# A change to a kernel

A Trainium2 kernel in raw Bass. Each change is traced through the code before it is run; then its result is given, and at the end why.

## The inputs

From the reference program:

~~~python
D_MODEL = 1024
BATCH = 1
SEQ = 128
DEPTH = 2
DEC_BATCH = 1
DEC_SEQ = 256
PAST_LEN = 128
GRID_W = 64
EPS = 1e-6
ATT_HEADS = 8
ATT_KV_HEADS = 2
HEAD_DIM = 64
ATT_GROUP = ATT_HEADS // ATT_KV_HEADS
ATT_W = ATT_HEADS * HEAD_DIM
KV_W = ATT_KV_HEADS * HEAD_DIM
ATT_COLS = ATT_W + 2 * KV_W
WINDOW = 128
BLK = 128
ROPE_BASE = 10000.0
RW_HEADS = 4
RW_HD = 64
RW_W = RW_HEADS * RW_HD
RW_W_RANK = 32
RW_A_RANK = 32
RW_G_RANK = 64
RW_COLS = 3 * RW_W + RW_W_RANK + RW_A_RANK + RW_G_RANK
RW_DECAY_SCALE = 0.606531
RW_GN_EPS = 64e-5
SSD_HEADS = 4
SSD_HD = 64
SSD_W = SSD_HEADS * SSD_HD
SSD_GROUPS = 2
SSD_STATE = 64
SSD_CONV_K = 3
SSD_CONV_DIM = SSD_W + 2 * SSD_GROUPS * SSD_STATE
SSD_CHUNK = 128
SSD_COLS = SSD_W + SSD_CONV_DIM + SSD_HEADS
IN_COLS = ATT_COLS + RW_COLS + SSD_COLS
MIX_W = ATT_W + RW_W + SSD_W
N_EXPERTS = 16
N_GROUPS = 4
EXP_PER_GROUP = N_EXPERTS // N_GROUPS
TOP_K = 2
D_FF = 256
MOE_BLK = 128
kernel_name = 'hybrid_diffusion_prefix_trunk_step'
~~~

The reference program's inputs, by name, type and shape:

~~~text
x_prompt: float32 [1, 128, 1024]
x_sample: float32 [1, 256, 1024]
cache_k: float32 [1, 2, 128, 2, 64]
cache_v: float32 [1, 2, 128, 2, 64]
state_rwkv: float32 [1, 2, 2, 4, 64, 64]
state_ssd: float32 [1, 2, 2, 4, 64, 64]
c: float32 [1, 1024]
c_ctx: float32 [1024]
w_mod: float32 [2, 1024, 6144]
b_mod: float32 [2, 6144]
norm1_w: float32 [2, 1024]
norm2_w: float32 [2, 1024]
w_in: float32 [2, 1024, 2436]
w_out: float32 [2, 1024, 1024]
q_norm_w: float32 [2, 64]
k_norm_w: float32 [2, 64]
attn_sink: float32 [2, 8]
rw_mu: float32 [2, 2, 896]
rw_w0: float32 [2, 2, 256]
rw_w_up: float32 [2, 2, 32, 256]
rw_a0: float32 [2, 2, 256]
rw_a_up: float32 [2, 2, 32, 256]
rw_g_up: float32 [2, 64, 256]
rw_k_k: float32 [2, 256]
rw_k_a: float32 [2, 256]
rw_r_k: float32 [2, 4, 64]
rw_ln_w: float32 [2, 256]
rw_ln_b: float32 [2, 256]
ssd_conv_w: float32 [2, 3, 512]
ssd_conv_b: float32 [2, 512]
ssd_dt_bias: float32 [2, 2, 4]
ssd_a_log: float32 [2, 2, 4]
ssd_d: float32 [2, 4]
ssd_norm_w: float32 [2, 256]
router_w: float32 [1024, 16]
router_bias: float32 [16]
exp_gate: float32 [2, 16, 1024, 256]
exp_up: float32 [2, 16, 1024, 256]
exp_down: float32 [2, 16, 256, 1024]
~~~

## The kernel

This version passes the check below. Parts that the changes do not touch are left out, as marked.

~~~python
import concourse.bass as bass
from concourse import mybir
from contextlib import ExitStack
DEPTH = 2
P = 128
D = 1024
KT = D // P
TILES = 3
COL = [0, P + 1, 2 * P + 1]
W = 3 * P + 1
LAT = COL[1]
SEGMENTS = [(0, 0, P), (1, LAT, W)]
# ... lines 13 to 19 left out
U_PLACE = {c: n for n, c in enumerate(U_ORDER)}
DT_ROWS = 64
EXPERTS = 16
GROUPS = 4
EXPERT_ITEMS = 3
TOP_K = 2
SLOT = 64
BLOCKS = (TILES * P * TOP_K - EXPERTS) // SLOT + EXPERTS
MORE = BLOCKS - EXPERTS
ITEM = 2048
GATHERED = 4
MOD_ITEMS, IN_ITEMS, OUT_ITEMS = 24, 10, 4
DENSE_ITEMS = MOD_ITEMS + IN_ITEMS + OUT_ITEMS
LAYER_ITEMS = DENSE_ITEMS + EXPERTS * EXPERT_ITEMS
SLOTS = 5
MOD_CHUNKS = 12
MOD_PLACES = ["start", "norm1", "sc0", "sc2", "pv1", "pv2", "ssd", "ys", "norm2", "rows", "tail"]
MOD_AT = {(0, "start"): 2, (0, "norm1"): 2, (0, "sc0"): 1, (0, "sc2"): 1, (0, "pv1"): 1, (0, "pv2"): 1,
          (0, "ssd"): 1, (0, "ys"): 1, (0, "norm2"): 1, (0, "rows"): 1, (0, "tail"): 2,
# ... lines 39 to 42 left out
def modulation_schedule():
    queue = [(l, c) for l in range(DEPTH) for c in range(MOD_CHUNKS)]
# ... lines 45 to 52 left out
def modulation_steps(l, place):
    out, pending = [], []
    for at in [(m, x) for m in range(DEPTH) for x in MOD_PLACES]:
        steps = [("modT", *chunk) for chunk in pending]
        pending = []
        for chunk in MOD_SCHEDULE[at]:
            steps.append(("mod", *chunk))
            steps += [("modT", *x) for x in pending]
            pending = [chunk]
        if at[1] == "norm1":
            steps += [("modT", *x) for x in pending]
# ... lines 64 to 77 left out
def batch_of(q, d):
    return RW_BATCHES.index((chunk_of(q, d) // 2, d))
# ... lines 80 to 85 left out
def rw_order():
# ... lines 87 to 89 left out
    for first in (0, 2, 4):
        extra = behind[first]
        for n, step in enumerate(RW_STEPS):
# ... lines 93 to 113 left out
CONST_COLS, CONST_N = columns([
# ... lines 115 to 117 left out
    ("router", 256), ("rbias", 16), ("ones", 128), ("block", MORE), ("slot", GATHERED * SLOT), ("bmod0", 48), ("bmod1", 48),
    ("n1_0", 8), ("n1_1", 8), ("n2_0", 8), ("n2_1", 8), ("eps", 1), ("eps_kk", 1), ("eps_gn", 1)])
def psum_plan():
# ... lines 121 to 123 left out
    def fill(l, place):
        for step in modulation_steps(l, place):
            g("a" if step[0] == "mod" else "v", *step)
    for l in range(DEPTH):
        fill(l, "start")
        g("a", "ms", l, 1)
        fill(l, "norm1")
# ... lines 131 to 150 left out
        for step, t in ATT_STEPS:
            if step == "scores":
                for i in range(8 if t else 2):
                    g("a", "sc", l, t, i)
                if t != 1:
                    fill(l, f"sc{t}")
            else:
# ... lines 158 to 161 left out
                if t:
                    fill(l, f"pv{t}")
# ... lines 164 to 205 left out
        fill(l, "ssd")
# ... lines 207 to 215 left out
        fill(l, "ys")
# ... lines 217 to 223 left out
        fill(l, "norm2")
# ... lines 225 to 231 left out
        fill(l, "rows")
        for k in range(KT // 2):
            g("a", "xp", l, k)
        g("v", "gu", l, 0)
        for b in range(EXPERTS):
            if b + 1 < EXPERTS:
                g("v", "gu", l, b + 1)
            g("v", "hT", l, b)
            if b + 2 >= GATHERED:
                g("a", "xb", l, b + 2)
            g("v", "down", l, b)
        for b in range(EXPERTS, BLOCKS):
            g("v", "gu", l, b)
            if b + 2 < BLOCKS:
                g("a", "xb", l, b + 2)
            g("v", "hT", l, b)
            g("v", "down", l, b)
        fill(l, "tail")
# ... lines 250 to 253 left out
def weight_stream(plan):
    out = []
    for key, _ in plan:
# ... lines 257 to 263 left out
        elif kind == "gu":
            out += [(("expert", l, rest[0], i), key) for i in range(2)]
        elif kind == "down":
            out.append((("expert", l, rest[0], 2), key))
# ... lines 268 to 270 left out
HOMES = [("ring", i) for i in range(SLOTS)] + [("u", i) for i in range(U_HOMES)] \
    + [("arena", i) for i in range(ARENA_HOMES)] + [("sq", 0), ("hT", 0)]
def homes_of(stream, plan):
    order_of = {key: n for n, (key, _) in enumerate(plan)}
    last, number = [None] * len(HOMES), [0] * len(HOMES)
    home, before, count, early = [], [], [], set()
    was_lent = False
    for n, (where, _) in enumerate(stream):
        kind = where[0]
        wide = kind == "expert" and where[2] < EXPERTS
        at = order_of[stream[n][1]]
# ... lines 282 to 286 left out
        if n and wide and stream[n - 1][0][0] != "expert":
            for i in range(SLOTS, len(HOMES)):
                last[i] = None
        used = lambda i: (-1, i) if last[i] is None else (order_of[stream[last[i]][1]], last[i])
        extra = [i for i in range(SLOTS, len(HOMES)) if wide and last[i] is None]
        i = extra[0] if extra else min(range(len(HOMES) if wide else KEPT if lent else SLOTS), key=used)
        number[i] += 1
        home.append(i)
# ... lines 295 to 300 left out
    for n, (where, _) in enumerate(stream):
        if n not in early:
            loads.append(n)
        after = []
        nxt = stream[n + 1][0] if n + 1 < len(stream) else None
        if where[0] == "fixed" and where[2] == MOD_ITEMS + IN_ITEMS + OUT_ITEMS - 1:
            l, after = where[1], ["u", "arena"]
        if nxt is not None and nxt[0] == "expert" and where[0] == "fixed":
            l, after = nxt[1], after + ["sq", "hT"]
        loads += [m for m in sorted(early) if after and stream[m][0][1] == l and HOMES[home[m]][0] in after]
    assert sorted(loads) == list(range(len(stream)))
    return home, before, count, loads
def program(nc, a):
# ... lines 314 to 318 left out
    with ctx:
# ... lines 320 to 356 left out
        x_slots = nc.dram_tensor("x_slots", (BLOCKS * SLOT, D), fp32, kind="Internal").ap()
        y_slots = nc.dram_tensor("y_slots", (BLOCKS * SLOT, D), fp32, kind="Internal").ap()
# ... lines 359 to 380 left out
        S = [[carve(rw, 4, 64) for _ in range(2)] for _ in range(2)]
# ... lines 382 to 397 left out
        diag = [carve(lent, 8, P) for _ in range(2)]
        att_cols = carve(lent, 3 * 64)
        v_tm = y_rw.rearrange("p k n -> p (k n)")[:, 0:TILES * P].rearrange("p (t n) -> p t n", t=TILES)
        tail = [u_flat, 0, 13 * (W + 2)]
        probsT = carve(tail, 3, 8, P)
        tail[1] = tail[2] - 4 * W
        assert tail[1] >= 3 * 8 * P
        conv = carve(tail, 4, W)
        rw2 = [arena, reuse, AREN]
        tail = [u_flat, 0, 13 * (W + 2)]
        spare = [tmp, 0, 2 * W]
        g4 = [carve(rw2, 4, 4, 64) for _ in RW_BATCHES]
# ... lines 410 to 417 left out
        power = [carve(tail, 2, 4, 64) for _ in range(2)]
        x_sol = carve(tail, 4, 64)
        inv = [carve(tail, 4, 64) for _ in range(2)]
        invT = [carve(tail, 4, 64) for _ in RW_BATCHES]
        cross = [carve(spare, 4, 64) for _ in range(2)]
        r_values = [carve(tail, 4, 64) for _ in range(CHUNKS)]
# ... lines 424 to 445 left out
        hid = [carve(mo, P) for _ in range(2)]
        hidT = [carve(mo, P) for _ in range(2)]
        xb = [carve(mo, D) for _ in range(2)]
        xbT = carve(mo, GATHERED, KT, SLOT)
        ye = [carve(mo, 512) for _ in range(2)]
        arena_homes = [carve(mo, ITEM) for _ in range(ARENA_HOMES)]
# ... lines 452 to 459 left out
        picks_2 = carve(mo2, TILES, GATHERED * SLOT)
        picks = carve(mo2, TILES, GATHERED * SLOT)
# ... lines 462 to 475 left out
            return ap.broadcast_to(shape)
        plan = psum_plan()
        stream = weight_stream(plan)
        home, item_before, item_count, load_order = homes_of(stream, plan)
        index = {key: n for n, (key, _) in enumerate(plan)}
        read_no = {}
        count = {"a": 0, "v": 0}
        for key, consumer in plan:
            count[consumer] += 1
            read_no[key] = count[consumer]
        psum_filled = sem("psum_filled")
        psum_read = {"a": sem("psum_read_by_scalar"), "v": sem("psum_read_by_vector")}
        opened = [0]
        released = {"a": 0, "v": 0}
        def open_bank(pe, *key):
            n = index[key]
            assert n == opened[0], (key, plan[opened[0]])
            opened[0] += 1
            if n >= 8:
                old, consumer = plan[n - 8]
                pe.wait_ge(psum_read[consumer], read_no[old])
            return banks[n % 8]
        def filled(eng, *key):
            eng.wait_ge(psum_filled, index[key] + 1)
            return banks[index[key] % 8]
        def read(*key):
            consumer = plan[index[key]][1]
            released[consumer] += 1
            assert read_no[key] == released[consumer], key
            return psum_read[consumer]
        def taken(eng, *key):
            eng.wait_ge(psum_read[plan[index[key]][1]], read_no[key])
        def blocks_used(eng, l):
# ... lines 509 to 515 stand in the diff
            first, end = block_groups(l, b)
            before = reads_before(consumer, first)
            n = reads_before(consumer, end) - before
            if n:
                eng.wait_ge(psum_read[consumer], before)
                eng.nop().then_inc(psum_read[consumer], n)
        item_ready = [sem(f"weights_ready_{name}{i}") for name, i in HOMES]
        consts_loaded = sem("consts_loaded")
        cond_loaded = sem("cond_loaded")
        x_loaded = sem("x_loaded")
        small_loaded = sem("small_loaded")
        out_written = sem("out_written")
        gaps_cleared = sem("gaps_cleared")
        cond_ready = sem("cond_ready")
        scond_cleared = sem("scond_cleared")
        xsq_ready = sem("xsq_ready")
        h_scaled = sem("h_scaled")
        h_ready = sem("h_ready")
        qk_sq_ready = sem("qk_sq_ready")
        qn_ready = sem("qn_ready")
        rope_ready = sem("rope_ready")
        shifted_ready = sem("shifted_ready")
        probs_ready = sem("probs_ready")
        kv_copied = sem("kv_copied")
        lora_in_ready = sem("lora_in_ready")
        rw_values_ready = sem("rw_values_ready")
        lora_ready = sem("lora_ready")
        kk_sq_ready = sem("kk_sq_ready")
        bonus_in_ready = sem("bonus_in_ready")
        decay_arg_ready = sem("decay_arg_ready")
        kb_exp_ready = sem("kb_exp_ready")
        ar_exp_ready = sem("ar_exp_ready")
        factors_ready = sem("factors_ready")
        state_ready = sem("state_ready")
# ... lines 550 to 570 left out
        gate_ready = sem("gate_ready")
        blocks_ready = sem("blocks_ready")
        picks_ready = sem("picks_ready")
        scattered = sem("scattered")
        xb_loaded = [sem(f"xb_loaded{i}") for i in range(2)]
        more_xb_loaded = [[sem(f"xb_loaded_{l}_{b}") for b in range(EXPERTS + 2, BLOCKS)] for l in range(DEPTH)]
        y_written = [sem(f"y_written{i}") for i in range(2)]
        more_y_written = [[sem(f"y_written_{l}_{b}") for b in range(EXPERTS, BLOCKS)] for l in range(DEPTH)]
        def wait_stored(eng, l, b):
            if b < EXPERTS:
                eng.wait_ge(y_written[b % 2], 32 * (l * (EXPERTS // 2) + b // 2 + 1))
            else:
                eng.wait_ge(more_y_written[l][b - EXPERTS], 32)
        y_gathered = [sem(f"y_gathered{t}") for t in range(TILES)]
        y_summed = sem("y_summed")
        chain_v = sem("vector_chain")
        chain_a = sem("scalar_chain")
        block = ctx.enter_context(nc.Block())
        @block.sync
        def _(sp):
            sp.dma_start(cond[:, :], a["cond"][:, :]).then_inc(cond_loaded, 16)
            def home_free(l, n):
                name, i = HOMES[home[n]]
                if item_before[n] is not None:
                    filled(sp, *stream[item_before[n]][1])
                elif name == "u":
                    sp.wait_ge(gated_sq_ready, l + 1)
                elif name == "arena" or name == "ring" and n >= SLOTS:
                    sp.wait_ge(mix_ready, l + 1)
                elif name == "sq":
                    filled(sp, "ms", l, 2)
                elif name == "hT":
                    filled(sp, "hm", l, TILES - 1, 1)
            def stage_of(n):
                return int(index[stream[n][1]] > index["yt", 0, TILES - 1, 1])
# ... lines 606 to 622 stand in the diff
                if m == 2:
                    sp.dma_start(consts[:, :], a["consts"][:, :]).then_inc(consts_loaded, 16)
                if m == 4:
                    sp.dma_start(xT, shaped(a["x"][:, :], KT, W)).then_inc(x_loaded, 16)
                    sp.dma_start(small[:, :], a["small"][0]).then_inc(small_loaded, 16)
                if kind == "expert":
                    b, j = where[2:]
                    if b == EXPERTS // 2 and j == 0 and l < DEPTH - 1:
                        sp.wait_ge(mix_ready, l + 1)
# ... lines 632 to 641 stand in the diff
                    load_item(stage_of(n), n, a["weights"][l * LAYER_ITEMS + where[2]])
        @block.gpsimd
        def _(pool):
            pool.wait_ge(zeros_set, 1)
            filled(pool, "u", 0, 3)
            pool.dma_start(x_slots.rearrange("(b p) c -> p b c", p=SLOT),
                           bc(o_flat[0:SLOT, 0:D], 1, BLOCKS)).then_inc(slots_cleared, 16)
            pool.dma_start(y_slots[EXPERTS * SLOT:, :].rearrange("(b p) c -> p b c", p=SLOT),
                           bc(o_flat[0:SLOT, 0:D], 1, BLOCKS - EXPERTS)).then_inc(slots_cleared, 16)
            for l in range(DEPTH):
                pool.wait_ge(kv_copied, 2 * (l + 1))
                pool.dma_start(a["new_k"][l], new_k[l][:, :]).then_inc(out_written, 16)
                pool.dma_start(a["new_v"][l], new_v[l][:, :]).then_inc(out_written, 16)
                taken(pool, "st", l, CONTEXT_STEPS - 1, 1)
                pool.dma_start(shaped(a["new_rw"][l], 4, 64), state_rw[l]).then_inc(out_written, 16)
                taken(pool, "hst", l, 1)
                pool.dma_start(shaped(a["new_ssd"][l], 4, 64), state_ssd[l]).then_inc(out_written, 16)
                pool.wait_ge(slots_cleared, 32)
                pool.wait_ge(rows_ready, l + 1)
                taken(pool, "hm", l, TILES - 1, 1)
                for k in range(2):
                    for t in range(TILES):
                        c = k * TILES + t
                        pool.indirect_dma_start(x_slots, bass.IndirectOffsetOnAxis(rows[:, c:c + 1], 0),
                                                h_tm[:, t, :], None).then_inc(scattered, 16)
                used = blocks_used(pool, l)
                def load_tokens(b):
                    if b >= GATHERED + 2:
                        taken(pool, "xb", l, b - 2)
                    loaded = xb_loaded[b % 2] if b < EXPERTS + 2 else more_xb_loaded[l][b - EXPERTS - 2]
                    pool.dma_start(xb[b % 2][0:SLOT, :], x_slots[b * SLOT:(b + 1) * SLOT, :]).then_inc(loaded, 16)
                pool.wait_ge(scattered, 6 * 16 * (l + 1))
                for b in range(GATHERED, GATHERED + 2):
                    load_tokens(b)
                def store_block(b):
                    taken(pool, "down", l, b)
                    done = y_written[b % 2] if b < EXPERTS else more_y_written[l][b - EXPERTS]
                    for k in range(2):
# ... lines 680 to 698 stand in the diff
                        pool.indirect_dma_start(y[:, t, :], None, y_slots,
                                                bass.IndirectOffsetOnAxis(rows[:, c:c + 1], 0))\
                            .then_inc(y_gathered[t], 16)
            taken(pool, "yt", DEPTH - 1, TILES - 1, 1)
            pool.dma_start(shaped(a["y"][:, :], KT, W), xT).then_inc(out_written, 16)
            pool.wait_ge(out_written, 16 * (4 * DEPTH + 1))
        HALVES = (slice(0, 64), slice(64, P))
        @block.tensor
        def _(pe):
            items = [0]
            def next_item():
                n = items[0]
                pe.wait_ge(item_ready[home[n]], 16 * item_count[n])
                items[0] += 1
                return home_at[home[n]]
            def mm(out, lhsT, rhs, start=True, stop=True):
                return nc.tensor.matmul(out, lhsT, rhs, start=start, stop=stop, skip_group_check=True)
            def tr(out, in_, n=P):
                return nc.tensor.transpose(out, in_, C("ident")[0:n, 0:n])
            def mean_square(l, which):
                bank = open_bank(pe, "ms", l, which)
                for k in range(KT):
                    pe.wait_ge(xsq_ready, KT * (2 * l + which - 1) + k + 1)
                    last = mm(bank[:, 0:W], C("ones"), sq[:, k, :], k == 0, k == KT - 1)
                last.then_inc(psum_filled, 1)
                fill(l, f"norm{which}")
            def project(item, off, src, kts, out, m=P, ready=None):
                for k in range(kts):
                    if ready is not None:
                        pe.wait_ge(h_ready, ready + k + 1)
                    last = mm(out, item[:, off + k * m:off + (k + 1) * m], src[:, k, :], k == 0, k == kts - 1)
                return last
            def fill(l, place):
                for kind, ml, c in modulation_steps(l, place):
                    bank = open_bank(pe, kind, ml, c)
                    if kind == "mod":
                        if (ml, c) == (0, 0):
                            pe.wait_ge(cond_ready, 1)
                        for i in range(2):
                            item = shaped(next_item(), 4, 512)
                            for k in range(4):
                                for j in range(4):
                                    last = mm(bank[32 * j:32 * j + 32, 0:P], scond[:, 4 * i + k, :],
                                              item[:, k, j * P:(j + 1) * P], i + k == 0, i * k == 3)
                    else:
                        if (ml, c) == (0, 0):
                            pe.wait_ge(consts_loaded, 16)
                        taken(pe, "mod", ml, c)
                        last = tr(bank[:, 0:P], mod_rows[c % 2][:, 0:P])
                    last.then_inc(psum_filled, 1)
# ... lines 749 to 809 left out
            def attention(l):
                def att_scores(t):
                    c0 = COL[t]
                    if t == 0:
                        banks_ = [open_bank(pe, "sc", l, 0, g) for g in range(2)]
                        pe.wait_ge(rope_ready, l + 1)
                        for m in range(4):
                            for g, side in enumerate(HALVES):
# ... lines 818 to 822 left out
                    for m in range(4):
# ... lines 824 to 826 left out
                        for g, side in enumerate(HALVES):
                            mm(banks_[g][:, 0:2 * P], qn[side, m, c0:c0 + P], qn[side, 4, LAT:W], False, False)
                        for g, side in enumerate(HALVES):
                            mm(banks_[g][:, 2 * P:3 * P], qn[side, m, c0:c0 + P], Lp("kc", side), False, True)\
                                .then_inc(psum_filled, 1)
                def att_values(t):
# ... lines 833 to 843 left out
                    for b in range(key_tiles(t)):
                        for g, side in enumerate(HALVES):
# ... lines 846 to 854 left out
                for step, t in ATT_STEPS:
                    if step == "scores":
                        att_scores(t)
                        if t != 1:
                            fill(l, f"sc{t}")
                    else:
                        att_values(t)
                        if t:
                            fill(l, f"pv{t}")
# ... lines 864 to 873 left out
            def inverse_step(l, step, b):
# ... lines 875 to 877 left out
                if step == "matrices":
# ... lines 879 to 881 left out
                    for i in range(2):
                        for k in range(2):
                            for c, q in enumerate(HALVES):
                                c0 = COL[t] + CHUNK * c
                                for half, p in enumerate(HALVES):
# ... lines 887 to 892 left out
                    for i in range(2):
                        for c, q in enumerate(HALVES):
                            c0 = COL[t] + CHUNK * c
                            for half, p in enumerate(HALVES):
# ... lines 897 to 941 left out
            def recurrence_step(l, step, q):
# ... lines 943 to 959 left out
                if step == "values":
                    bank = open_bank(pe, "rv", l, q)
                    taken(pe, "tt", l, batches[1], 1)
                    for j in range(4):
                        for d, side in enumerate(sides):
# ... lines 965 to 968 left out
                elif step == "carry":
# ... lines 970 to 974 left out
                    for i in range(2):
                        for d, side in enumerate(sides):
                            for half, p in enumerate(HALVES):
# ... lines 978 to 981 left out
                elif step == "solve":
# ... lines 983 to 987 left out
                    for j in range(4):
                        for d, side in enumerate(sides):
                            last = mm(bank[side, 64 * j:64 * j + 64], invT[batches[d]][side, j, :], rhs[side, j, :])
                    last.then_inc(psum_filled, 1)
                elif step == "state":
                    banks_ = [open_bank(pe, "st", l, q, d) for d in range(2)]
                    taken(pe, "kbt", l, batches[1])
                    for j in range(4):
                        for d, side in enumerate(sides):
# ... lines 997 to 1000 left out
                    for j in range(4):
                        for d, side in enumerate(sides):
# ... lines 1003 to 1007 left out
                elif step == "output":
                    banks_ = [open_bank(pe, "y", l, q, d) for d in range(2)]
                    taken(pe, "x", l, q)
                    for k, left in ((1, None), (3, x_sol)):
                        for j in range(4):
                            for d, side in enumerate(sides):
# ... lines 1014 to 1037 left out
            def ssd(l):
                fill(l, "ssd")
# ... lines 1040 to 1062 left out
                for s, (t, d) in enumerate(SSD_STATES):
# ... lines 1064 to 1070 left out
                fill(l, "ys")
# ... lines 1072 to 1106 left out
            def moe(l):
# ... lines 1108 to 1134 left out
                fill(l, "rows")
# ... lines 1136 to 1147 left out
                def transposed(b):
                    bank = open_bank(pe, "xb", l, b)
                    if b < EXPERTS + 2:
                        each = (EXPERTS + 2 - GATHERED) // 2
                        pe.wait_ge(xb_loaded[b % 2], 16 * (l * each + (b - GATHERED) // 2 + 1))
                    else:
                        pe.wait_ge(more_xb_loaded[l][b - EXPERTS - 2], 16)
# ... lines 1155 to 1157 left out
                def gate_up(b):
                    bank = open_bank(pe, "gu", l, b)
                    if b < GATHERED:
                        taken(pe, "xp", l, KT // 2 - 1)
                    else:
                        taken(pe, "xb", l, b)
                    for i in range(2):
                        item = shaped(next_item(), 4, 512)
                        for k in range(4):
                            for c in range(2):
                                last = mm(bank[64 * c:64 * c + 64, 0:256], xbT[:, b % GATHERED, 4 * i + k, :],
                                          item[:, k, 256 * c:256 * c + 256], i + k == 0, i * k == 3)
                    last.then_inc(psum_filled, 1)
                def turn(b):
                    bank = open_bank(pe, "hT", l, b)
                    taken(pe, "gu", l, b)
                    tr(bank[:, 0:P], hid[b % 2]).then_inc(psum_filled, 1)
                def down(b):
                    item = shaped(next_item(), 2, 2, 512)
                    bank = open_bank(pe, "down", l, b)
                    taken(pe, "hT", l, b)
                    for f in range(2):
                        for c in range(2):
                            last = mm(bank[64 * c:64 * c + 64, :], hidT[b % 2][:, 64 * f:64 * f + 64],
                                      item[:, f, c, :], f == 0, f == 1)
                    last.then_inc(psum_filled, 1)
                gathered()
                used = blocks_used(pe, l)
                gate_up(0)
                for b in range(EXPERTS):
                    if b + 1 < EXPERTS:
                        gate_up(b + 1)
                    turn(b)
# ... lines 1191 to 1209 stand in the diff
                        bank = open_bank(pe, "yt", l, t, k)
                        if k == 0:
                            pe.wait_ge(y_summed, TILES * l + t + 1)
                        for i in range(4):
                            c = (4 * k + i) * P
                            last = tr(bank[:, i * P:(i + 1) * P], y1[:, t, c:c + P])
                        last.then_inc(psum_filled, 1)
            for l in range(DEPTH):
                fill(l, "start")
                mean_square(l, 1)
                in_projection(l)
                attention(l)
                for step, b in RW_ORDER:
                    rwkv_step(l, step, b)
                rwkv_norm(l)
                ssd(l)
                out_projection(l)
                mean_square(l, 2)
                moe(l)
            assert opened[0] == len(plan)
        @block.scalar
        def _(act):
            chain = [0]
            def link(ins):
                chain[0] += 1
                ins.then_inc(chain_a, 1)
                act.wait_ge(chain_a, chain[0])
            def f(out, in_, func, **kw):
                return nc.scalar.activation(out, in_, func, **kw)
            def inverse_root(out, n, eps, *key):
                bank = filled(act, *key)
                link(f(out, bank[:, 0:W], ACT.Ln, bias=C(eps), scale=1.0 / n))
                f(out, out, ACT.Exp, scale=-0.5).then_inc(read(*key), 1)
            def fill(l, place):
                for kind, ml, c in modulation_steps(l, place):
                    if kind == "modT":
                        continue
                    bank = filled(act, "mod", ml, c)
                    f(mod_rows[c % 2][:, 0:P], bank[:, 0:P], ACT.Copy).then_inc(read("mod", ml, c), 1)
            def squares(l, which):
# ... lines 1250 to 1253 left out
                elif l:
                    for t, (lo, hi) in enumerate(((0, LAT), (LAT, COL[2]), (COL[2], W))):
# ... lines 1256 to 1263 left out
                fill(l, f"norm{which}")
# ... lines 1265 to 1321 left out
            def attention(l):
# ... lines 1323 to 1342 left out
                def copies(t):
                    for g in range(2):
                        for b in range(key_tiles(t)):
                            if plan[index["pT", l, t, g, b]][1] == "a":
# ... lines 1347 to 1361 left out
                for step, t in ATT_STEPS:
                    if step == "scores":
# ... lines 1364 to 1366 left out
                        if t != 1:
                            fill(l, f"sc{t}")
                    else:
# ... lines 1370 to 1372 left out
                        if t:
                            fill(l, f"pv{t}")
# ... lines 1375 to 1404 left out
            def ssd(l):
# ... lines 1406 to 1418 left out
                f(decay_in, decay_in, ACT.Exp)
                f(chunk_decay, total_b, ACT.Exp).then_inc(din_ready, 1)
                act.wait_ge(le_arg_ready, l + 1)
                f(le, le, ACT.Exp).then_inc(le_ready, 1)
                fill(l, "ys")
            def moe(l):
                bank = filled(act, "lg", l)
                f(logits, bank[0:32 * TILES, 0:P], ACT.Copy).then_inc(read("lg", l), 1)
                for t in range(TILES):
                    for k in range(2):
                        bank = filled(act, "hm", l, t, k)
                        f(h_tm[:, t, 512 * k:512 * k + 512], bank[:, :], ACT.Copy).then_inc(read("hm", l, t, k), 1)
                        if (t, k) == (0, 0):
                            bank = filled(act, "lgT", l)
                            f(shaped(rt[:, 1, :], TILES, 16), shaped(bank[:, 0:32 * TILES], TILES, 32)[:, :, 0:16],
                              ACT.Sigmoid).then_inc(read("lgT", l), 1)
                fill(l, "rows")
                def gate(b):
                    bank = filled(act, "gu", l, b)
                    if b:
                        taken(act, "gu", l, b - 1)
                    f(sg, bank[:, 0:P], ACT.Silu).then_inc(gate_ready, 1)
                def copy_tokens(b):
                    bank = filled(act, "xb", l, b)
                    f(xbT[:, b % GATHERED, :, :], shaped(bank[:, :], KT, SLOT), ACT.Copy).then_inc(read("xb", l, b), 1)
                for k in range(KT // 2):
                    bank = filled(act, "xp", l, k)
                    for i in range(2):
                        last = f(xbT[:, :, 2 * k + i, :], shaped(bank[:, i * 256:(i + 1) * 256], GATHERED, SLOT), ACT.Copy)
                    last.then_inc(read("xp", l, k), 1)
                used = blocks_used(act, l)
                gate(0)
                for b in range(EXPERTS):
                    if b + 1 < EXPERTS:
# ... lines 1453 to 1466 stand in the diff
            f(scond[:, :, 0:2], shaped(cond[:, :], KT, 2), ACT.Silu).then_inc(cond_ready, 1)
            for l in range(DEPTH):
                fill(l, "start")
                squares(l, 1)
                if l == 0:
                    act.wait_ge(gaps_cleared, 1)
                in_projection(l)
                attention(l)
                ssd_steps(l)
                act.wait_ge(conv_ready, l + 1)
                f(u[:, UX:UDT, 1:W + 1], conv, ACT.Silu).then_inc(silu_ready, 1)
                f(u[:, UZ:UZ + 2, 1:W + 1], u[:, UZ:UZ + 2, 1:W + 1], ACT.Silu).then_inc(z_ready, 1)
                for step, b in RW_ORDER:
                    rwkv_step(l, step, b)
                for i in range(2):
                    inverse_root(tmp[:, i * W:(i + 1) * W], 64, "eps_gn", "gnv", l, i)
                fill(l, "ssd")
                ssd(l)
                inverse_root(tmp[:, 0:W], 256, "eps", "yms", l)
                squares(l, 2)
                moe(l)
        @block.vector
        def _(dve):
            v = nc.vector
            chain = [0]
            def link(ins):
                chain[0] += 1
                ins.then_inc(chain_v, 1)
                dve.wait_ge(chain_v, chain[0])
            def tt(out, x, y, op):
                return v.tensor_tensor(out, x, y, op)
            def stt(out, x, s, y, op0, op1):
                return v.scalar_tensor_tensor(out, x, s, y, op0, op1)
# ... lines 1500 to 1502 left out
            def norm(l, which):
# ... lines 1504 to 1507 left out
                fill(l, f"norm{which}")
# ... lines 1509 to 1513 left out
            def fill(l, place):
                for kind, ml, c in modulation_steps(l, place):
                    if kind == "mod":
                        continue
                    bank = filled(dve, "modT", ml, c)
                    out = mod[:, 4 * c:4 * c + 4, :]
                    bm = bc(C(f"bmod{ml}")[:, 4 * c:4 * c + 4], 2, 2)
                    tt(out, shaped(bank[:, 0:P], 4, 32)[:, :, 0:2], bm, ALU.add).then_inc(read("modT", ml, c), 1)
                    for scale, name, last_chunk in ((scale1, "n1", 3), (scale2, "n2", 9)):
                        if c == last_chunk:
                            taken(dve, "modT", ml, c)
                            sc = mod[:, 4 * c - 4:4 * c + 4, :]
                            link(stt(scale, sc, 1.0, bc(C(f"{name}_{ml}"), 2, 2), ALU.add, ALU.mult))
# ... lines 1527 to 1545 left out
            def attention(l):
# ... lines 1547 to 1585 left out
                def copies(t):
                    for g in range(2):
                        for b in range(key_tiles(t)):
                            if plan[index["pT", l, t, g, b]][1] == "v":
# ... lines 1590 to 1594 left out
                for step, t in ATT_STEPS:
                    if step == "scores":
                        maxima(t)
                        if t != 1:
                            fill(l, f"sc{t}")
                    else:
                        probabilities(t)
                        copies(t)
                        if t:
                            fill(l, f"pv{t}")
# ... lines 1605 to 1836 left out
            def ssd(l):
# ... lines 1838 to 1864 left out
                for s, (t, d) in enumerate(SSD_STATES):
# ... lines 1866 to 1883 left out
                for s, (t, d) in enumerate(SSD_STATES):
# ... lines 1885 to 1896 left out
                fill(l, "ys")
# ... lines 1898 to 1918 left out
            def routing(l):
# ... lines 1920 to 1965 left out
                first, more = rt[:, 17, 16:32], rt[:, 17, 32:48]
                tt(more, ends, nb, ALU.subtract)
# ... lines 1968 to 1973 left out
                link(tt(more, more, C("rank16"), ALU.add))
                link(ts(more, more, float(SLOT), -float(SLOT), ALU.mult, ALU.add))
                link(ts(rt[:, 20, :], rt[:, 19, :], SLOT - 0.5, None, ALU.is_gt))
                link(tt(g3(20), g3(20), bc(more, 1, TILES), ALU.mult))
# ... lines 1978 to 1981 left out
                v.tensor_reduce(rt[:, 22, 0:3], g3(20), X, ALU.add)
                link(v.tensor_reduce(rt[:, 22, 3:6], g3(21), X, ALU.add))
                v.tensor_copy(rows[:, :], rt[:, 22, 0:6]).then_inc(rows_ready, 1)
                for k, out in ((0, picks), (1, picks_2)):
                    last = tt(out, bc(C("slot"), 1, TILES), bc(rt[:, 22, 3 * k:3 * k + 3], 2, GATHERED * SLOT),
                              ALU.is_equal)
                link(last)
                tt(picks, picks, picks_2, ALU.add).then_inc(picks_ready, 1)
                tt(rt[:, 20, :], rt[:, 14, :], rt[:, 1, :], ALU.mult)
                link(tt(rt[:, 21, :], rt[:, 15, :], rt[:, 1, :], ALU.mult))
                v.tensor_reduce(w12[:, 0, :], g3(20), X, ALU.add)
                link(v.tensor_reduce(w12[:, 1, :], g3(21), X, ALU.add))
                link(tt(rt[:, 10, 0:3], w12[:, 0, :], w12[:, 1, :], ALU.add))
                link(v.reciprocal(rt[:, 10, 4:7], rt[:, 10, 0:3]))
                link(tt(w12, w12, bc(rt[:, 10, 4:7], 1, 2), ALU.mult))
                fill(l, "rows")
            def moe(l):
                def gated(b):
                    dve.wait_ge(gate_ready, BLOCKS * l + b + 1)
                    bank = filled(dve, "gu", l, b)
                    tt(hid[b % 2], sg, bank[:, P:2 * P], ALU.mult).then_inc(read("gu", l, b), 1)
                def turned(b):
                    bank = filled(dve, "hT", l, b)
                    v.tensor_copy(hidT[b % 2], bank[:, 0:P]).then_inc(read("hT", l, b), 1)
                def keep(b):
                    bank = filled(dve, "down", l, b)
                    if b >= 2:
                        wait_stored(dve, l, b - 2)
                    v.tensor_copy(ye[b % 2], bank[:, :]).then_inc(read("down", l, b), 1)
                used = blocks_used(dve, l)
                gated(0)
                for b in range(EXPERTS):
                    if b + 1 < EXPERTS:
# ... lines 2015 to 2033 stand in the diff
                        bank = filled(dve, "yt", l, t, k)
                        for i in range(4):
                            n = 4 * k + i
                            out = xT[:, n, COL[t]:COL[t] + P]
                            last = stt(out, bank[:, i * P:(i + 1) * P], mod[:, 40 + n, g:g + 1], out,
                                       ALU.mult, ALU.add)
                        last.then_inc(read("yt", l, t, k), 1)
                taken(dve, "yt", l, TILES - 1, 1)
            v.memset(scond, 0.0).then_inc(scond_cleared, 1)
            v.memset(u[:, :, 0:1], 0.0)
            v.memset(u[:, :, W + 1:W + 2], 0.0)
            v.memset(o_flat[:, :], 0.0).then_inc(zeros_set, 1)
            v.memset(cols[:, :], 0.0).then_inc(gaps_cleared, 1)
            dve.wait_ge(gaps_cleared, 1)
            dve.wait_ge(consts_loaded, 16)
            dve.wait_ge(x_loaded, 16)
            for l in range(DEPTH):
                fill(l, "start")
                dve.wait_ge(small_loaded, 16 * (l + 1))
                norm(l, 1)
                if l:
                    v.memset(u[:, :, 0:1], 0.0)
                    v.memset(u[:, :, W + 1:W + 2], 0.0)
                    v.memset(o[:, :, P:LAT], 0.0)
                keep = cols[:, 0:7]
                link(tt(keep, Lp("mu0"), Lp("mu1"), ALU.add))
                ts(cols[:, 8:10], Lp("ka"), -1.0, 1.0, ALU.mult, ALU.add)
                link(ts(keep, keep, -1.0, 1.0, ALU.mult, ALU.add))
                for c in range(U_TILES):
                    if c % 2 == 0:
                        bank = filled(dve, "u", l, c)
                        tile = U_ORDER[c]
                        v.tensor_copy(u[:, tile, 1:W + 1], bank[:, 0:W]).then_inc(read("u", l, c), 1)
# ... lines 2067 to 2094 left out
                fill(l, "ssd")
# ... lines 2096 to 2103 left out
def constants():
# ... lines 2105 to 2121 left out
    for d in range(2):
        c[f"rw{d}"] = np.concatenate([small(strict[d]), small(incl[d])] * 2, 1)
        c[f"nd{d}"] = small(strict[1 - d] * same(16))
        c[f"ssd{d}"] = np.where(incl[d], 0.0, NEG)
# ... lines 2126 to 2140 left out
    c["slot"] = np.broadcast_to(np.arange(GATHERED * SLOT), (P, GATHERED * SLOT))
# ... lines 2142 to 2151 left out
def kernel(**inputs):
# ... lines 2153 to 2155 left out
    x = {k: np.asarray(v) for k, v in inputs.items()}
# ... lines 2157 to 2164 left out
    for l in range(DEPTH):
# ... lines 2166 to 2170 left out
        w = x["w_mod"][l].reshape(2, 4, P, MOD_CHUNKS, 512).transpose(3, 0, 2, 1, 4)
# ... lines 2172 to 2181 left out
        for e in range(EXPERTS):
            gu = np.stack([x["exp_gate"][l, e], x["exp_up"][l, e]], 1).reshape(2, 4, P, 2, 2, P)
            weights[n:n + 2] = gu.transpose(0, 2, 1, 4, 3, 5).reshape(2, P, ITEM)
# ... lines 2185 to 2229 left out
    for name, (lo, hi) in CONST_COLS.items():
# ... lines 2231 to 2238 left out
    a = {k: nc.dram_tensor(k, v.shape, f32, kind="ExternalInput").ap() for k, v in arrays.items()}
    a.update({k: nc.dram_tensor(k, v, f32, kind="ExternalOutput").ap() for k, v in shapes.items()})
# ... lines 2241 to 2248 left out
~~~

## The check

Each version is built for the chip and then run in the instruction-level simulator with its race detector on. The run must end, and the outputs must be finite and agree with the reference within bounds. A version can fail by a data race, a semaphore race, a deadlock, NaN or inf, wrong values, a read of memory that it has not written, or a refusal by the build. The simulator fills memory that was never written with NaN and refuses most reads of bytes that still belong to an earlier tile. The race detector takes semaphore waits and drains, with what follows from them, as order. Queue order serves between TensorE's matmuls and transposes, except in the row-tile case below; on another engine it does not order a compute instruction's write after an earlier compute instruction's read, whatever the distance. It also counts as data races, when nothing orders them, two engines on one PSUM bank and 32-partition quadrant, reads included; two matmuls from different row tiles of one tiling mode into one bank and quadrant; and two Pool instructions in which different Q7 cores both read or both write the same 16 partitions, the cores being counted from each operand's start partition. A wait on an engine's compute instruction covers its earlier compute instructions. Most reads of SBUF or PSUM bytes last written under another tensor's name are refused, padding included.

## Change 1, to the kernel above

~~~diff
--- before.py
+++ after.py
@@ -509,7 +509,7 @@
             eng.wait_ge(blocks_ready, l + 1)
             return eng.value_load(block_expert[0:1, MORE:MORE + 1], min_val=0, max_val=BLOCKS)
         def block_groups(l, b):
-            return index["gu", l, b], index["down", l, b] + 1
+            return index["gu", l, b], index["down", l, BLOCKS - 1] + 1
         def reads_before(consumer, n):
             return sum(c == consumer for _, c in plan[:n])
         def skip_reads(eng, consumer, l, b):
@@ -606,17 +606,22 @@
             def load_item(l, n, src):
                 home_free(l, n)
                 sp.dma_start(home_at[home[n]], src).then_inc(item_ready[home[n]], 16)
-            def load_more(l, b, items, used):
+            def load_more(l, b, used):
+                if b == BLOCKS:
+                    return
+                items = [n for n, (where, _) in enumerate(stream) if where[:2] == ("expert", l) and where[2] >= b]
                 with sp.If(used > b):
                     expert = sp.value_load(block_expert[0:1, b - EXPERTS:b - EXPERTS + 1], min_val=0,
                                            max_val=EXPERTS - 1)
-                    for j, n in enumerate(items):
+                    for j, n in enumerate(items[:EXPERT_ITEMS]):
                         load_item(l, n, a["weights"][bass.ds(expert * EXPERT_ITEMS + (l * LAYER_ITEMS + DENSE_ITEMS + j), 1)]
                                   .rearrange("a p n -> (a p) n"))
+                    load_more(l, b + 1, used)
                 with sp.Else():
-                    for n in items:
-                        sp.wait_ge(item_ready[home[n]], 16 * (item_count[n] - 1))
-                        sp.nop().then_inc(item_ready[home[n]], 16)
+                    for i in sorted({home[n] for n in items}):
+                        counts = [item_count[n] for n in items if home[n] == i]
+                        sp.wait_ge(item_ready[i], 16 * (counts[0] - 1))
+                        sp.nop().then_inc(item_ready[i], 16 * len(counts))
             for m, n in enumerate(load_order):
                 where = stream[n][0]
                 kind, l = where[:2]
@@ -632,10 +637,8 @@
                         sp.dma_start(small[:, :], a["small"][l + 1]).then_inc(small_loaded, 16)
                     if b < EXPERTS:
                         load_item(l, n, a["weights"][l * LAYER_ITEMS + DENSE_ITEMS + b * EXPERT_ITEMS + j])
-                    elif j == 0:
-                        if b == EXPERTS:
-                            used = blocks_used(sp, l)
-                        load_more(l, b, [n, n + 1, n + 2], used)
+                    elif j == 0 and b == EXPERTS:
+                        load_more(l, b, blocks_used(sp, l))
                 else:
                     if l and where[2] == MOD_ITEMS:
                         sp.wait_ge(y_gathered[1], 32 * l)
@@ -680,19 +683,25 @@
                         pool.dma_start(y_slots[b * SLOT:(b + 1) * SLOT, 512 * k:512 * k + 512],
                                        ye[b % 2][SLOT * k:SLOT * k + SLOT, :]).then_inc(done, 16)
                 for b in range(EXPERTS):
-                    if GATHERED + 2 <= b + 4 < EXPERTS + 2:
+                    if GATHERED + 2 <= b + 4 < BLOCKS:
                         load_tokens(b + 4)
                     store_block(b)
-                for b in range(EXPERTS, BLOCKS):
+                def store_more(b):
+                    if b == BLOCKS:
+                        return
                     with pool.If(used > b):
-                        if b + 2 < BLOCKS:
-                            load_tokens(b + 2)
+                        if b + 4 < BLOCKS:
+                            load_tokens(b + 4)
                         store_block(b)
+                        store_more(b + 1)
+                        wait_stored(pool, l, b)
+                        if b + 4 < BLOCKS:
+                            pool.wait_ge(more_xb_loaded[l][b + 4 - EXPERTS - 2], 16)
+                store_more(EXPERTS)
                 for b in (EXPERTS - 2, EXPERTS - 1):
                     wait_stored(pool, l, b)
-                for b in range(EXPERTS, BLOCKS):
-                    with pool.If(used > b):
-                        wait_stored(pool, l, b)
+                for b in (EXPERTS + 2, EXPERTS + 3):
+                    pool.wait_ge(more_xb_loaded[l][b - EXPERTS - 2], 16)
                 for t in range(TILES):
                     for k, y in enumerate((y1, y2)):
                         c = k * TILES + t
@@ -1191,19 +1200,23 @@
                     if b + 2 >= GATHERED:
                         transposed(b + 2)
                     down(b)
-                for b in range(EXPERTS, BLOCKS):
+                def more(b):
+                    if b == BLOCKS:
+                        return
                     with pe.If(used > b):
                         gate_up(b)
                         if b + 2 < BLOCKS:
                             transposed(b + 2)
                         turn(b)
                         down(b)
+                        more(b + 1)
                     with pe.Else():
                         first, end = block_groups(l, b)
                         pe.wait_ge(psum_filled, first)
                         for consumer in "av":
                             pe.wait_ge(psum_read[consumer], reads_before(consumer, first))
                         pe.nop().then_inc(psum_filled, end - first)
+                more(EXPERTS)
                 fill(l, "tail")
                 for t in range(TILES):
                     for k in range(2):
@@ -1453,14 +1466,18 @@
                         gate(b + 1)
                     if b + 2 >= GATHERED:
                         copy_tokens(b + 2)
-                for b in range(EXPERTS, BLOCKS):
+                def more(b):
+                    if b == BLOCKS:
+                        return
                     with act.If(used > b):
                         gate(b)
                         if b + 2 < BLOCKS:
                             copy_tokens(b + 2)
+                        more(b + 1)
                     with act.Else():
                         skip_reads(act, "a", l, b)
-                        act.nop().then_inc(gate_ready, 1)
+                        act.nop().then_inc(gate_ready, BLOCKS - b)
+                more(EXPERTS)
                 fill(l, "tail")
             act.wait_ge(cond_loaded, 16)
             act.wait_ge(scond_cleared, 1)
@@ -2015,19 +2032,24 @@
                         gated(b + 1)
                     turned(b)
                     keep(b)
-                for b in range(EXPERTS, BLOCKS):
+                def more(b):
+                    if b == BLOCKS:
+                        return
                     with dve.If(used > b):
                         gated(b)
                         turned(b)
                         keep(b)
+                        more(b + 1)
                     with dve.Else():
                         skip_reads(dve, "v", l, b)
-                fill(l, "tail")
+                more(EXPERTS)
                 for t in range(TILES):
                     dve.wait_ge(y_gathered[t], 32 * (l + 1))
                     link(ts(y1[:, t, :], y1[:, t, :], w12[:, 0, t:t + 1], None, ALU.mult))
                     stt(y1[:, t, :], y2[:, t, :], w12[:, 1, t:t + 1], y1[:, t, :], ALU.mult, ALU.add)\
                         .then_inc(y_summed, 1)
+                fill(l, "tail")
+                taken(dve, "modT", l, MOD_CHUNKS - 1)
                 for t in range(TILES):
                     g = min(t, 1)
                     for k in range(2):
~~~

### Trace

1. Hunks in order.
   - `block_groups` now ends at the last block's "down" group.
   - SP: `load_more` recurses, and its Else credits the `item_ready` of each home for every remaining item. The call in the load loop happens once, at b == EXPERTS, j == 0.
   - Pool: the main loop loads tokens up to block 19. `store_more` is nested, and its stores and loads are awaited inside the If. Blocks 18 and 19 are awaited unconditionally.
   - PE, ACT and DVE: `more(b)` nests the blocks. Each Else skips all remaining groups, and `gate_ready` receives BLOCKS - b.
   - DVE: `fill(l, "tail")` moves behind the weighted sums, and a `taken` on modT chunk 11 is added.

2. Constants. BLOCKS = (3·128·2 − 16)//64 + 16 = 752//64 + 16 = 11 + 16 = 27. The extra blocks are 16 to 26. The plan for b ≥ 16 emits gu b, xb b+2 (only for b ≤ 24), hT b, down b. The range from gu b to down 26 is therefore contiguous and contains nothing foreign. From b = 16 it holds 11·3 + 9 = 42 groups, 33 read by "v" and 9 by "a".

3. PE, with used = 17 as a middle case. `more(16)` runs gu 16, xb 18, hT 16, down 16, then enters `more(17)`, whose condition fails. That Else waits `psum_filled` ≥ first and both `psum_read` ≥ `reads_before(consumer, first)`, and adds end − first = 38. Returning from the nested block, the Else of 16 is not taken, so groups 17 to 26 are credited once. With used = 16 the credit is 42, and with used = 27 no Else runs. `open_bank` calls in Python still advance `opened` once per group, so the final assert holds.

4. Can the PE nop run ahead of a matmul still in flight? A nop is a sequencer instruction, and the Trainium skill's page on PSUM says its increment does not signal completion of earlier engine work. Here `pe.wait_ge(psum_filled, first)` precedes it and is met only by the last real group's increment. That closes the question.

5. DVE and ACT skips. `skip_reads` waits on the engine's own count "before", then adds n. DVE always has n ≥ 3. ACT has n = 9 at b = 16, 8 at 17, and 0 at b = 25 and 26, where neither wait nor nop is emitted. The following `act.nop().then_inc(gate_ready, BLOCKS - b)` then has no wait before it. Could it pass a Silu?
   - For used = 16, the wait covers the copy of xb 17, issued after gate(15), so gate(15) is finished. For used = 17 it covers the copy of xb 18, after gate(16).
   - Only used = 25 or 26 reaches the bare nop. That needs 25 or more blocks out of 768 assignments over 16 experts, where 48 per expert is the mean and a block takes 64. The old code put an equally bare nop there, so the change opens nothing on that path, and ordinary routing stays well below it.

6. `gate_ready` totals. With used = 17, layer 0 gives 17 + (27 − 17) = 27. Layer 1's first wait is BLOCKS·1 + 0 + 1 = 28. The totals agree for every used.

7. SP. The Else at b collects all items with `where[2] >= b`. At b = 16 that is 33 items. Per home it waits 16·(counts[0] − 1) and adds 16·len(counts). Are the counts of one home consecutive? `number[i]` rises in stream order, and only expert items lie between gu 16 and down 26, so they are. The wait means the earlier DMA on that home has fully landed, so a PE wait on an earlier count cannot be filled by the nop. A later load adds its own 16, and PE waits for the whole sum.

8. A following load into such a home calls `home_free`, which waits on `psum_filled` for the skipped group. PE's single credit supplies it after all real groups, and previous readers in that home are earlier groups. In the taken case, block 17's items wait on PE's progress in the same stream order, and PE does not wait for anything SP issues after them. No cycle appears. Whether `early` can hold extra items depends on left-out lines 295 to 300, and nothing printed suggests it.

9. Nested `value_load`: each level loads `expert` and uses it before recursing. The number of value loads is the same as before (11 per layer). The Trainium skill does not say how many registers there are. `Else` still follows directly on its own `If`.

10. Pool loads. In the main loop b = 2 loads 6, b = 14 loads 18, and b = 15 loads 19.
    - Block 18 waits `taken xb 16`, produced at PE's b = 14 before down 14.
    - Block 19 waits `taken xb 17`, produced at b = 15 before down 15.
    - Neither PE step needs store 14 or 15. DVE's keep(15) needs store 13, already issued. No deadlock follows.
    - In `store_more(16)`, load 20 waits xb 18, which PE does exactly when used > 16. In `store_more(22)`, load 26 waits xb 24, under used > 22. At b = 23 nothing is loaded.

11. Unconsumed loads. With used = 16, blocks 18 and 19 are loaded but not transposed. The final loop waits `more_xb_loaded[l][0]` and `[1]` ≥ 16, so no DMA into `xb` survives into the gathers or the next layer. With used = 17, load 20 is also awaited, in the If of 16, index 20 − 18 = 2. These semaphores are per layer and block, so a second increment cannot meet them. The `x_slots` bytes read were zeroed for all BLOCKS, so nothing unwritten is read. Layer 1's scatter comes after these waits on the same queue.

12. Stores. Blocks 16 and up are awaited inside their own If, in reverse order, after all are issued. 14 and 15 are awaited afterwards, and their cumulative counts cover earlier even and odd blocks. The gathers thus see all stores landed. DVE's keep(18) waits store 16, issued in `store_more(16)` before recursion.

13. The moved tail. Layer 0 places: start 2, norm1 4, sc0 5, sc2 6, pv1 7, pv2 8, ssd 9, ys 10, norm2 11, rows 12 chunks. Chunk 11 is issued at rows, and by the printed loop its modT falls into the tail, as the first step there. Before, the links of the weighted sums stood between that write of `mod[:, 44:48]` and the `stt` reads. Is the read now unguarded? `taken(dve, "modT", l, MOD_CHUNKS - 1)` waits the write's own increment, so it is ordered. Chunk 10 was written at rows, with many links since.

14. Deadlock through the move? PE runs its tail groups T to T+3, then yt at T+4 to T+9. The yt of T+8 needs group T, modT(0, 11), read by DVE. DVE reads it after all `y_summed`, which depend only on `y_gathered` from Pool, and Pool depends on nothing in the tail. The order of vector reads in the plan (modT, then yt) is kept, so the `released` assert holds. The tail's modT(1, 0) writes `mod[:, 0:4]`, last read by ScalarE's bias in layer 0's first norm; PE waits for that by `h_ready` before the u groups, and DVE waits for those.

15. Weighing. Counts, banks and buffers balance for each used that the routing can plausibly give. The riskiest new access is the unconditional token load into `xb` for blocks 18 and 19, closed by `pool.wait_ge(more_xb_loaded[l][b - EXPERTS - 2], 16)`. Next is the later modT read, closed by the added `taken`. What remains is nesting depth in the builder and the ungated `gate_ready` nop at used 25 or 26. The forecast is a pass.

Verdict before the run: it passes the check (chance of passing: 82 in 100).

### Result

The version passed the check. It also gave the right result on a Trainium2 chip.

## Why change 1 passed

A near version failed with a data race:

~~~text
RaceCondition: Single-core race (core 0)
READ(sb_mod) without proper synchronization with prior op WRITE(sb_mod) which is DVE instruction #612, but this READ is only synchronized with DVE instructions through #610.
Prior Instruction I-12405 : DVE TensorTensor wait:S[psum_filled]>=417 out=[dt.float32@sb_mod_set+88:[[96, 128], [1, 8]]] in=[dt.float32@bank0_set:[[512, 128], [32, 4], [1, 2]], dt.float32@sb_consts_set+3677:[[3764, 128], [1, 4], [0, 2]]] op=AluOpType.add  update:S[psum_read_by_vector]++1
[cut]
~~~

From that version to this one:

~~~diff
--- before.py
+++ after.py
@@ -1204,5 +1204,4 @@
                     if b == BLOCKS:
                         return
-                    opened[0] = index["gu", l, b]
                     with pe.If(used > b):
                         gate_up(b)
@@ -2051,4 +2050,5 @@
                         .then_inc(y_summed, 1)
                 fill(l, "tail")
+                taken(dve, "modT", l, MOD_CHUNKS - 1)
                 for t in range(TILES):
                     g = min(t, 1)
~~~

The easiest place to break is the moved `fill(l, "tail")`. By the `MOD_AT` entries for layer 0, chunk 11's modT falls first in that tail. It writes `mod[:, 44:48]`, and the `stt` of the output transposes reads `mod[:, 40 + n, g:g + 1]`, so n = 4 to 7 read that chunk. Before the change, the links in the weighted sums stood between. Now only `taken(dve, "modT", l, MOD_CHUNKS - 1)` does.

The near version lacks that line, and its message names the write: offset 88 with 8 elements is chunk 11, since 2·44 = 88. The read, whose instruction is cut from the message, is synchronized with DVE only through #610 while the write is #612. The reader is likely the first `stt` with n = 4, in layer 0. `filled(dve, "yt", ...)` gives no cover there: in layer 0 the reuse of modT 11's bank is waited for only eight groups later. The near version's extra `opened[0] = index["gu", l, b]` sets a value that the count already has.

The rule comes from the check as stated and the message. The Trainium skill's page on VectorE agrees that queue order and the DRAIN do not make a same-engine read-after-write safe. It also measured that one intervening DVE op removed the staleness, so harm on a chip in the near version is not run and unsettled.

The trace in hindsight. Step 13 decided it: it asked whether the `stt` reads were left unguarded and closed that with the added `taken`, the very line whose absence raced. One slip there: "with many links since" for chunk 10. The printed code has three, one per tile in the weighted sums; one is enough.

Recounted and right: 42 groups (33 and 9), 38 at used = 17, 33 items, `gate_ready` 27 and 28, index 2 for block 20.

Step 8 rested on left-out lines about `early`, step 9 on an unstated register count. The pass settles the builder's acceptance of the nesting and the tested routing's counts. It does not settle the bare `gate_ready` nop at used 25 or 26 (not run); the passing version has that, as did the code before.

To carry over. When a block of VectorE writes is moved next to its readers on the same engine, list which waits used to lie between each write and read, and check that a wait or an explicit drain still covers the last moved write that they read.
